# A change to a kernel

A Trainium2 kernel in Tile for eight cores. Each change is traced through the code before it is run; then its result is given, and at the end why.

## The inputs

From the reference program:

~~~python
D_MODEL = 1024
BATCH = 1
SEQ = 1024
DEPTH = 2
GRID_W = 64
CTX_LEN = 256
HEAD_DIM = 64
ROPE_THETA = 10000.0
EPS = 1e-6
ATTN_SCALE = HEAD_DIM ** -0.5
Q_BLOCK = 128
ATT_WIDTH = D_MODEL // 2
ATT_HEADS = ATT_WIDTH // HEAD_DIM
ATT_KV_HEADS = ATT_HEADS // 4
ATT_GROUP = ATT_HEADS // ATT_KV_HEADS
ATT_KV_WIDTH = ATT_KV_HEADS * HEAD_DIM
POOL_WINDOWS = (2, 4, 8, 16)
POOL_WIDTH = D_MODEL // 4
POOL_GROUP_DIM = POOL_WIDTH // len(POOL_WINDOWS)
NA_WIDTH = D_MODEL // 4
NA_HEADS = NA_WIDTH // HEAD_DIM
NA_KH_MAX = 8
NA_KW = 16
MIX_WIDTH = ATT_WIDTH + POOL_WIDTH + NA_WIDTH
IN_SPLITS = (ATT_WIDTH, ATT_KV_WIDTH, ATT_KV_WIDTH, ATT_WIDTH,
             POOL_WIDTH, POOL_WIDTH,
             NA_WIDTH, NA_WIDTH, NA_WIDTH, NA_WIDTH)
IN_OFFSETS = tuple(int(o) for o in np.cumsum((0,) + IN_SPLITS))
IN_WIDTH = IN_OFFSETS[-1]
SPLIT_POINTS = IN_OFFSETS[1:-1]
kernel_name = "hybrid_parallel_heads_diffusion_block"
_drawn_inputs = setup_float32
def setup_float32(seed: int = 0) -> dict:
    key = jax.random.key(0)
    ks = jax.random.split(key, 16)
    f32 = jnp.float32
    n = lambda k, shape: jax.random.normal(k, shape, f32)
    return {
        "x": n(ks[0], (BATCH, SEQ, D_MODEL)),
        "c": n(ks[1], (BATCH, D_MODEL)),
        "ctx": n(ks[2], (BATCH, CTX_LEN, D_MODEL)),
        "c_ctx": n(ks[3], (D_MODEL,)),
        "norm_gain": 1.0 + 0.02 * n(ks[4], (DEPTH, D_MODEL)),
        "w_mod": 0.5 * D_MODEL ** -0.5 * n(ks[5], (DEPTH, D_MODEL, 3 * D_MODEL)),
        "b_mod": 0.02 * n(ks[6], (DEPTH, 3 * D_MODEL)),
        "w_in": D_MODEL ** -0.5 * n(ks[7], (DEPTH, D_MODEL, IN_WIDTH)),
        "att_q_gain": 1.0 + 0.02 * n(ks[8], (DEPTH, HEAD_DIM)),
        "att_k_gain": 1.0 + 0.02 * n(ks[9], (DEPTH, HEAD_DIM)),
        "pool_w": POOL_GROUP_DIM ** -0.5 * n(ks[10], (DEPTH, len(POOL_WINDOWS), POOL_GROUP_DIM, POOL_GROUP_DIM)),
        "pool_scale": 1.0 + 0.02 * n(ks[11], (DEPTH, POOL_WIDTH)),
        "na_q_gain": 1.0 + 0.02 * n(ks[12], (DEPTH, HEAD_DIM)),
        "na_k_gain": 1.0 + 0.02 * n(ks[13], (DEPTH, HEAD_DIM)),
        "na_rpb": 0.1 * n(ks[14], (DEPTH, NA_HEADS, 2 * NA_KH_MAX - 1, 2 * NA_KW - 1)),
        "w_out": MIX_WIDTH ** -0.5 * n(ks[15], (DEPTH, MIX_WIDTH, D_MODEL)),
    }
def setup_float32(seed=0):
    import zlib
    import numpy as np
    out = dict(_drawn_inputs(seed))
    spreads = {}
    factors = {'ctx': 5.203,
     'norm_gain': 8.0,
     'b_mod': 4.77,
     'att_q_gain': 8.0,
     'att_k_gain': 8.0,
     'pool_scale': 8.0,
     'na_q_gain': 8.0,
     'na_k_gain': 8.0,
     'na_rpb': 28.187}
    for name, (base, spread) in spreads.items():
        noise = np.random.default_rng([zlib.crc32(name.encode()), seed]).standard_normal(out[name].shape)
        drawn = base * np.exp(spread * noise) if base else spread * noise
        out[name] = __import__('jax').numpy.asarray(drawn.astype(out[name].dtype))
    for name, factor in factors.items():
        out[name] = (out[name] * factor).astype(out[name].dtype)
    return out
def setup_inputs():
    return {k: jnp.asarray(v).astype(jnp.bfloat16) for k, v in setup_float32(0).items()}
~~~

## The kernel

This version passes the check below.

~~~python
from contextlib import ExitStack
import numpy as np
import concourse.bass as bass
import concourse.tile as tile
from concourse import mybir
F32 = mybir.dt.float32
F16 = mybir.dt.float16
BF = mybir.dt.bfloat16
ACT = mybir.ActivationFunctionType
ALU = mybir.AluOpType
AX = mybir.AxisListType
GROUPS = [list(range(8))]
EPS = 1e-6
NEG = -30000.0
MARGIN = 512
SHIFT = 434
RAWN = SHIFT + 186 + 3 * 465 + 9 * 31 + 64
RPB = 4 * 15 * 31
def input_shard_spec():
    c = ("core_a", "core_b", "hbm")
    return {
        "x": (None, c, None),
        "ctx": (None, c, None),
        "w_mod": (None, None, c),
        "b_mod": (None, c),
    }
def const_table():
    t = np.zeros((128, 512), np.float16)
    t[:, 0:128] = np.eye(128)
    for b in range(2):
        t[64 * b:64 * b + 64, 128 + 64 * b:192 + 64 * b] = 1.0
    for m in range(128):
        if m % 32 < 16:
            t[m + 16, 256 + m] = -1.0
        else:
            t[m - 16, 256 + m] = 1.0
    t[:, 384:512] = np.eye(128)[::-1]
    return t
def core_table():
    t = np.zeros((8, 128, 1280), np.float32)
    d = np.arange(128)
    inv = 10000.0 ** (-((d % 16).astype(np.float64)) / 16.0)
    for c in range(8):
        tok = 128 * c + np.arange(128)
        row, col = tok // 64, tok % 64
        pos = np.where(((d % 64) < 32)[:, None], row[None, :], col[None, :])
        ang = pos * inv[:, None]
        t[c, :, 0:128] = np.cos(ang)
        t[c, :, 128:160] = 1.0
        t[c, :, 160:288] = np.sin(ang)
        for j in range(2):
            for half in range(2):
                w = (2, 4, 8, 16)[2 * j + half]
                ps = slice(64 * half, 64 * half + 64)
                for n, base, seq, off in ((128, 128 * c, 1024, 0), (32, 32 * c, 256, 128)):
                    g = base + np.arange(n)
                    lo = np.maximum(g - w // 2, 0)
                    hi = np.minimum(g + w // 2 - 1, seq - 1)
                    t[c, ps, 320 + 160 * j + off:320 + 160 * j + off + n] = 1.0 / (hi - lo + 1)
        s = min(max(c - 2, 0), 3)
        r = 2 * c + np.arange(128) // 64
        qc = np.arange(128) % 64
        r0 = np.clip(r - 4, 0, 8)
        c0 = np.clip(qc - 8, 0, 48)
        kr = 2 * s + np.arange(640) // 64
        kc = np.arange(640) % 64
        ok = ((kr[None, :] >= r0[:, None]) & (kr[None, :] < r0[:, None] + 8)
              & (kc[None, :] >= c0[:, None]) & (kc[None, :] < c0[:, None] + 16))
        t[c, :, 640:1280] = np.where(ok, 0.0, NEG)[::-1]
    return t.astype(np.float16)
def kernel(tc, ins, outs):
    nc = tc.nc
    with ExitStack() as es:
        Kernel(tc, nc, ins, outs, es).run()
def weave(*lists):
    n = max(len(x) for x in lists)
    done = [0] * len(lists)
    for i in range(n):
        for k, x in enumerate(lists):
            to = (i + 1) * len(x) // n
            for f in x[done[k]:to]:
                f()
            done[k] = to
class Kernel:
    def __init__(self, tc, nc, ins, outs, es):
        self.tc, self.nc, self.ins, self.outs = tc, nc, ins, outs
        self.p = es.enter_context(tc.sbuf_pool(name="per", bufs=1))
        self.w = es.enter_context(tc.sbuf_pool(name="wts", bufs=1))
        self.t = es.enter_context(tc.sbuf_pool(name="tmp", bufs=2))
        self.ps = es.enter_context(tc.psum_pool(name="ps", bufs=1))
    def sm(self, shape, dt=F32):
        return self.ps.tile(shape, dt, name="sm", tag="sm", bufs=3)
    def st(self, shape=(128, 512), dt=F32):
        return self.ps.tile(list(shape), dt, name="st", tag="st", bufs=4)
    def ot(self, shape):
        return self.ps.tile(shape, F32, name="ot", tag="ot", bufs=1)
    def mm(self, out, l, r, start=True, stop=True, skip=False):
        return self.nc.tensor.matmul(out, lhsT=l, rhs=r, start=start, stop=stop, skip_group_check=skip)
    def after(self, inst, dep, sync=True):
        cls = mybir.DependencyClass.Sync if sync else mybir.DependencyClass.NoSync
        self.tc.add_manual_dep(inst.ins, dep.ins.name, mybir.DependencyInfo(cls, mybir.DependencyReason.DATA), reason="order of loads")
    def load_w(self, W, l, names, dep=None):
        nc, w = self.nc, self.w
        wi = self.ins["w_in"][l].rearrange("(j p) n -> p j n", p=128)
        wo = self.ins["w_out"][l]
        span = {"kva": (512, 768), "nk": (2048, 2304), "nv": (2304, 2560), "nq": (1792, 2048), "zb": (1280, 1792), "aq": (0, 512), "ag": (768, 1280), "ng": (2560, 2816)}
        for name in names:
            if name == "o":
                o = w.tile([128, 8, 1024], BF, name="wo", tag="wo")
                ds = [nc.sync.dma_start(out=o[0:64, 0:4, :], in_=wo[0:256, :].rearrange("(i p) n -> p i n", p=64)),
                      nc.sync.dma_start(out=o[64:128, 0:4, :], in_=wo[256:512, :].rearrange("(i p) n -> p i n", p=64)),
                      nc.sync.dma_start(out=o[:, 4:8, :], in_=wo[512:1024, :].rearrange("(j p) n -> p j n", p=128))]
            else:
                a, b = span[name]
                o = w.tile([128, 8, b - a], BF, name=name, tag=name)
                ds = [nc.sync.dma_start(out=o[:], in_=wi[:, :, a:b])]
            W[name] = o
            if dep is not None:
                for d in ds:
                    self.after(d, dep)
    def run(self):
        eng = mybir.EngineType
        with self.tc.manual_schedule(engines={eng.PE, eng.DVE, eng.Activation, eng.Pool}):
            self.body()
    def body(self):
        nc, tc, ins, p = self.nc, self.tc, self.ins, self.p
        nc.scalar.preload_act_table_set("natural_log_exp_and_others")
        CC = p.tile([128, 2, 8], BF, name="CC")
        XN = p.tile([128, 1024], BF, name="XN", tag="XN")
        CN = p.tile([32, 1024], BF, name="CN", tag="CN")
        SRa = p.tile([22, 128], BF, name="SRa")
        SRb = p.tile([12, 128], BF, name="SRb")
        IB = p.tile([128, 128], BF, name="IB")
        self.IB = IB
        CT = p.tile([128, 512], F16, name="CT")
        nc.sync.dma_start(out=IB[:], in_=nc.inline_tensor(np.eye(128).astype(mybir.dt.np(BF)), name="identb")[:, :])
        nc.scalar.dma_start(out=CN[:], in_=ins["ctx"][0])
        nc.gpsimd.dma_start(out=CC[:, 1, :], in_=ins["c_ctx"].rearrange("(p j) -> p j", j=8))
        nc.sync.dma_start(out=XN[:], in_=ins["x"][0])
        nc.scalar.dma_start(out=CC[:, 0, :], in_=ins["c"][0].rearrange("(p j) -> p j", j=8))
        WM = []
        wm = p.tile([128, 8, 512], BF, name="wm0", tag="wm0")
        nc.sync.dma_start(out=wm[:, :, 0:384], in_=ins["w_mod"][0].rearrange("(p j) n -> p j n", j=8))
        WM.append(wm)
        nc.scalar.dma_start(out=SRa[16:22, :], in_=ins["b_mod"].rearrange("l (j p) -> (l j) p", p=128))
        nc.scalar.dma_start(out=CT[:], in_=nc.inline_tensor(const_table(), name="constt")[:, :])
        nc.gpsimd.dma_start(out=SRa[0:16, :], in_=ins["norm_gain"].rearrange("l (j p) -> (l j) p", p=128))
        nc.gpsimd.dma_start(out=SRb[0:4, :], in_=ins["pool_scale"].rearrange("l (j p) -> (l j) p", p=128))
        for i, n in enumerate(("att_q_gain", "att_k_gain", "na_q_gain", "na_k_gain")):
            nc.gpsimd.dma_start(out=SRb[4 + 2 * i:6 + 2 * i, :].rearrange("l (t d) -> l t d", t=2),
                                in_=ins[n][:, :].unsqueeze(1).to_broadcast([2, 2, 64]))
        self.I16, self.BO, self.ROT = CT[:, 0:128], CT[:, 128:256], CT[:, 256:384]
        self.ONE = p.tile([128, 128], BF, name="ONE")
        nc.vector.memset(self.ONE[:], 1.0)
        self.J16 = CT[:, 384:512]
        pid = nc.partition_id()
        self.pid = pid
        self.s = (pid >= 3) + (pid >= 4) + (pid >= 5)
        ctab = nc.inline_tensor(core_table(), name="coret")
        TB = p.tile([128, 1280], F16, name="TB")
        self.COS, self.SIN, self.INV, self.MASK = TB[:, 0:160], TB[:, 160:320], TB[:, 320:640], TB[:, 640:1280]
        W = {}
        self.load_w(W, 0, ["kva"])
        self.epsb = p.tile([128, 1], F32, name="epsb")
        nc.vector.memset(self.epsb[:], EPS)
        self.forty = p.tile([128, 1], F32, name="forty")
        nc.vector.memset(self.forty[:], 40.0)
        self.setup_bufs()
        SC0 = p.tile([128, 2, 8], F32, name="SC0")
        SC = p.tile([128, 8, 2], F16, name="SC")
        nc.scalar.activation(SC0[:], CC[:], ACT.Exp, scale=-1.0)
        nc.vector.tensor_scalar_add(SC0[:], SC0[:], 1.0)
        nc.vector.reciprocal(SC0[:], SC0[:])
        nc.vector.tensor_mul(SC[:].rearrange("p j v -> p v j"), CC[:], SC0[:])
        XT = p.tile([128, 8, 160], F32, name="XT")
        self.XT = XT
        sqs = []
        for g in range(2):
            q = self.st([128, 4, 256], BF)
            for jj in range(4):
                j = 4 * g + jj
                nc.tensor.transpose(q[:, jj, 0:128], XN[:, 128 * j:128 * j + 128], IB[:])
                nc.tensor.transpose(q[:, jj, 128:160], CN[:, 128 * j:128 * j + 128], IB[0:32, 0:32])
            nc.vector.tensor_copy(XT[:, 4 * g:4 * g + 4, :], q[:, :, 0:160])
            sq = self.t.tile([128, 4, 160], BF, name="sqs", bufs=2)
            nc.scalar.activation(sq[:], q[:, :, 0:160], ACT.Square)
            sqs.append(sq)
        SM = p.tile([128, 34], F32, name="SM")
        pt = self.sm([128, 22], BF)
        nc.tensor.transpose(pt[:], SRa[:], IB[0:22, 0:22])
        nc.vector.tensor_copy(SM[:, 0:22], pt[:])
        self.SM = SM
        MG = [self.mod(0, WM[0], SC)]
        self.after(nc.sync.dma_start(out=TB[:], in_=ctab[bass.ds(pid, 1)].rearrange("o p f -> (o p) f")), self.mp)
        self.load_w(W, 0, ["nk", "aq", "nq", "nv", "zb"], self.mp)
        self.SSQ = self.ot([128, 160])
        for j in range(8):
            self.mm(self.SSQ[:], self.ONE[:], sqs[j // 4][:, j % 4, :], j == 0, j == 7)
        pt = self.sm([128, 12], BF)
        nc.tensor.transpose(pt[:], SRb[:], IB[0:12, 0:12])
        nc.vector.tensor_copy(SM[:, 22:34], pt[:])
        nc.vector.tensor_scalar_mul(SM[:, 26:28], SM[:, 26:28], 0.125)
        nc.vector.tensor_scalar_mul(SM[:, 30:32], SM[:, 30:32], 0.125)
        MG.append(None)
        self.W1 = {}
        for l in range(2):
            self.layer(l, W if l == 0 else self.W1, MG, WM, SC)
        self.final()
    def mod(self, l, wm, SC):
        nc, tc, p = self.nc, self.tc, self.p
        q = self.sm([128, 3, 2])
        for cc in range(3):
            for j in range(8):
                self.mm(q[:, cc, :], wm[:, j, cc * 128:cc * 128 + 128], SC[:, j, :], j == 0, j == 7)
        MP = p.tile([128, 6], F32, name=f"MP{l}")
        self.mp = nc.vector.tensor_add(MP[:].rearrange("p (c v) -> p c v", v=2), q[:],
                             self.SM[:, 16 + 3 * l:19 + 3 * l].unsqueeze(2).to_broadcast([128, 3, 2]))
        MG = p.tile([128, 8, 6], F32, name=f"MG{l}")
        with tc.collective(replica_groups=GROUPS, shared_outs=[MG[:]], sems=1, stream=f"m{l}") as cc:
            inc = cc.remote_dma_broadcast_einops(MG[:], MP[:], remote_sem=cc.sems[0], repeat="R p f -> S p R f")
            cc.wait_inc(cc.sems[0], inc, acquire=[MG[:]])
        return MG
    def rstd(self, out, q, n, shape):
        nc = self.nc
        ln = self.t.tile(shape, F32, name="ln" + str(shape[1]))
        nc.scalar.activation(ln[:], q, ACT.Ln, scale=1.0 / n, bias=self.epsb[:, 0:1])
        nc.scalar.activation(out, ln[:], ACT.Exp, scale=-0.5)
    def setup_bufs(self):
        nc, p = self.nc, self.p
        self.KA = [p.tile([128, 8, 160], F16, name=f"KA{i}") for i in range(2)]
        self.QA = [p.tile([128, 4, 128], F16, name=f"QA{i}") for i in range(2)]
        self.QC = [p.tile([128, 4, 32], F16, name=f"QC{i}") for i in range(2)]
        self.KC = [p.tile([128, 256], F16, name=f"KC{i}") for i in range(2)]
        self.KN = [p.tile([128, 2, 896], F16, name=f"KN{i}") for i in range(2)]
        self.QZ = [p.tile([128, 2, 160], F16, name=f"QZ{i}") for i in range(2)]
        self.QM = [p.tile([128, 2, 160], F16, name=f"QM{i}") for i in range(2)]
        for k in range(2):
            o = slice(64, 128) if k == 0 else slice(0, 64)
            for T in (self.KA, self.KC):
                nc.gpsimd.memset(T[k][o], 1.0)
            for T in (self.QA, self.QC, self.QZ, self.QM):
                nc.vector.memset(T[k][o], 0.0)
        self.KP = p.tile([128, 3, 160], F16, name="KP")
        self.VP = p.tile([128, 6, 65], F16, name="VP")
        self.VPc = p.tile([32, 6, 65], F16, name="VPc")
        nc.vector.memset(self.VP[:, :, 64:65], 1.0)
        nc.vector.memset(self.VPc[:, :, 64:65], 1.0)
        self.KG = p.tile([128, 8, 2, 160], F16, name="KG")
        self.VG = p.tile([128, 8, 6, 65], F16, name="VG")
        self.VN = p.tile([128, 5, 4, 65], F16, name="VN")
        self.VC = p.tile([128, 2, 6, 65], F16, name="VC")
        self.Z = p.tile([128, 2, 192], F32, name="Z")
        self.ZE = p.tile([128, 2, 32], F16, name="ZE")
        self.ZG = p.tile([128, 10, 64], F16, name="ZG")
        nc.vector.memset(self.ZG[:, 0, :], 0.0)
        nc.vector.memset(self.ZG[:, 9, :], 0.0)
        self.Vd = [nc.dram_tensor(f"vctx{l}", [256, 390], F16) for l in range(2)]
        PW = p.tile([128, 2, 2, 128], BF, name="PW")
        nc.vector.memset(PW[:], 0.0)
        self.PW = PW
        z = p.tile([1, MARGIN], BF, name="zrow")
        nc.vector.memset(z[:], 0.0)
        self.zrow = z
    def load_small(self):
        nc = self.nc
        for k in range(2):
            nc.gpsimd.memset(self.KN[k][slice(64, 128) if k == 0 else slice(0, 64)], 1.0)
        PW, z = self.PW, self.zrow
        pw = self.ins["pool_w"].rearrange("l (j t) i o -> t i (l j) o", t=2)
        for h in range(2):
            nc.gpsimd.dma_start(out=PW[64 * h:64 * h + 64, :, :, 64 * h:64 * h + 64].rearrange("p l j o -> p (l j) o"), in_=pw[h])
        wd = 2 * MARGIN + 2 * RPB
        self.scr = nc.dram_tensor("rpbs", [1, wd], BF)
        nc.gpsimd.dma_start(out=self.scr[:, 0:MARGIN], in_=z[:])
        nc.gpsimd.dma_start(out=self.scr[:, MARGIN + 2 * RPB:wd], in_=z[:])
        nc.gpsimd.dma_start(out=self.scr[:, MARGIN:MARGIN + 2 * RPB],
                            in_=self.ins["na_rpb"].rearrange("l h a b -> (l h a b)").unsqueeze(0))
    def load_bias(self, dep):
        nc, p = self.nc, self.p
        self.RAW = []
        for l in range(2):
            raw = p.tile([128, RAWN], BF, name=f"braw{l}")
            src = bass.AP(tensor=self.scr, offset=MARGIN + l * RPB + 6 * 31 - 48 - SHIFT, ap=[[31, 2], [1, 64], [1, RAWN]])
            self.after(nc.sync.dma_start(out=raw[:], in_=src), dep)
            self.RAW.append(raw)
    def bias(self, l):
        nc = self.nc
        B = self.p.tile([128, 4, 640], F16, name=f"BIAS{l}")
        e = (self.s - self.pid) * 62 + SHIFT
        r = self.RAW[l]
        for h in range(4):
            win = r[:, bass.ds(e + h * 465, 9 * 31 + 64)]
            src = bass.AP(tensor=win.tensor, offset=win.offset, ap=[win.ap[0], [31, 10], [1, 64]])
            nc.gpsimd.tensor_add(B[:, h, :].rearrange("p (a b) -> p a b", b=64), src, self.MASK.rearrange("p (a b) -> p a b", b=64))
        return B
    def layer(self, l, W, MG, WM, SC):
        nc, tc, p, t = self.nc, self.tc, self.p, self.t
        SM, XT = self.SM, self.XT
        ctxq = l == 0
        TW = 160 if ctxq else 128
        mg = MG[l][:].rearrange("p r (c v) -> p (r c) v", v=2)
        rs = t.tile([128, 160], F32, name="rsx", bufs=1)
        self.rstd(rs[:], self.SSQ[:], 1024, [128, 160])
        Aa = t.tile([128, 8, 2], F32, name="Aa", bufs=1)
        nc.vector.scalar_tensor_tensor(Aa[:], mg[:, 8:16, :], 1.0, SM[:, 8 * l:8 * l + 8].unsqueeze(2).to_broadcast([128, 8, 2]),
                                       op0=ALU.add, op1=ALU.mult)
        H = p.tile([128, 8, 160], F16, name="H")
        if l == 1:
            nc.gpsimd.memset(self.QA[0][64:65], 0.0)
            nc.gpsimd.memset(self.QA[1][0:1], 0.0)
        hn = t.tile([128, 8, 160], F32, name="G", tag="G", bufs=1)
        hc = t.tile([128, 8, 32], F32, name="hc", bufs=1)
        bc = lambda a: a.unsqueeze(2).to_broadcast([128, 4, 32])
        for g in range(2):
            js = slice(4 * g, 4 * g + 4)
            nc.gpsimd.tensor_mul(hc[:, js, :], XT[:, js, 128:160], bc(Aa[:, js, 1]))
        for g in range(4):
            js = slice(2 * g, 2 * g + 2)
            nc.vector.tensor_mul(hn[:, js, 0:128], XT[:, js, 0:128], rs[:, 0:128].unsqueeze(1).to_broadcast([128, 2, 128]))
        rsb = rs[:, 128:160].unsqueeze(1).to_broadcast([128, 4, 32])
        for g in range(2):
            js = slice(4 * g, 4 * g + 4)
            nc.gpsimd.tensor_mul(hc[:, js, :], hc[:, js, :], rsb)
            nc.gpsimd.tensor_add(H[:, js, 128:160], hc[:, js, :], bc(mg[:, js, 1]))
        for j in range(8):
            if j % 2:
                nc.scalar.activation(H[:, j, 0:128], hn[:, j, 0:128], ACT.Identity, scale=Aa[:, j, 0:1], bias=mg[:, j, 0:1])
            else:
                nc.vector.tensor_scalar(H[:, j, 0:128], hn[:, j, 0:128], Aa[:, j, 0:1], mg[:, j, 0:1], op0=ALU.mult, op1=ALU.add)
        def proj(out, wt, tw):
            for j in range(8):
                self.mm(out, wt(j), H[:, j, 0:tw], j == 0, j == 7)
        def proj2(out, w, i, tw):
            for j in range(8):
                for k in range(2):
                    c0 = 64 * i + 256 * k
                    self.mm(out[64 * k:64 * k + 64], w[:, j, c0:c0 + 64], H[:, j, 0:tw], j == 0, j == 7)
        def qknorm(raw, q, tag, sh):
            sq = t.tile([128] + sh, BF, name="sq" + tag, bufs=1)
            nc.scalar.activation(sq[:], raw, ACT.Square)
            f = sq[:].rearrange("p b c f -> p (b c) f") if len(sh) == 3 else sq[:]
            qf = [q[:, b, c, :] for b in range(sh[0]) for c in range(sh[1])] if len(sh) == 3 else [q[:, c, :] for c in range(sh[0])]
            for c, o in enumerate(qf):
                self.mm(o, self.BO, f[:, c, :])
            r = t.tile([128] + sh, F32, name="rs" + tag, bufs=1)
            nc.scalar.activation(r[:], q, ACT.Ln, scale=1.0 / 64, bias=self.epsb[:, 0:1])
            nc.scalar.activation(r[:], r[:], ACT.Exp, scale=-0.5)
            return r
        gcol = {n: SM[:, 26 + 2 * i + l:27 + 2 * i + l] for i, n in enumerate(("aq", "ak", "nq", "nk"))}
        lo, hi, full = slice(0, 64), slice(64, 128), slice(0, 128)
        KA, QA, KN, QZ, QM, QC, KC = self.KA, self.QA, self.KN, self.QZ, self.QM, self.QC, self.KC
        souts = [KA[0][lo], KA[1][hi], self.KG[:], self.VG[:], self.ZG[:, 1:9, :]]
        with tc.collective(replica_groups=GROUPS, shared_outs=souts + [self.Vd[l][:, :]], sems=6, stream=f"l{l}") as cc:
            sem = cc.sems
            qn = t.tile([128, 2, 2, TW], F16, name="qn", bufs=1)
            t1 = t.tile([128, 2, 2, TW], F16, name="rt1", bufs=1)
            t2 = t.tile([128, 2, 2, TW], F16, name="rt2", bufs=1)
            cb = self.COS.unsqueeze(1).to_broadcast([128, 2, 160])[:, :, 0:TW]
            sb = self.SIN.unsqueeze(1).to_broadcast([128, 2, 160])[:, :, 0:TW]
            qq = [self.st([128, 3, 160]) for b in range(2)]
            qs = [self.st([128, 3, 160]) for b in range(2)]
            gate_loads = []
            def q_chunk(b, c):
                if c < 2:
                    proj2(qq[b][:, c, 0:TW], W["aq"], 2 * b + c, TW)
                else:
                    proj(qq[b][:, 2, 0:TW], lambda j: W["nq"][:, j, 128 * b:128 * b + 128], TW)
            def q_norm(b):
                r = qknorm(qq[b][:, :, 0:TW], qs[b][:, :, 0:TW], "q%d" % b, [3, TW])
                gate_loads.append(nc.vector.scalar_tensor_tensor(qn[:, b], qq[b][:, 0:2, 0:TW], gcol["aq"], r[:, 0:2], op0=ALU.mult, op1=ALU.mult))
                nc.vector.tensor_mul(t1[:, b], qn[:, b], cb)
                for k, rows in ((0, lo), (1, hi)):
                    nc.vector.scalar_tensor_tensor(QZ[k][rows, b, 0:TW], qq[b][rows, 2, 0:TW], gcol["nq"][rows], r[rows, 2],
                                                   op0=ALU.mult, op1=ALU.mult)
            def q_rope(b):
                q = self.sm([128, 2, 160])
                for c in range(2):
                    self.mm(q[:, c, 0:TW], self.ROT, qn[:, b, c])
                nc.vector.tensor_mul(t2[:, b], q[:, :, 0:TW], sb)
                for k, rows in ((0, lo), (1, hi)):
                    nc.vector.tensor_add(QA[k][rows, 2 * b:2 * b + 2, :], t1[rows, b, :, 0:128], t2[rows, b, :, 0:128])
            kq = self.sm([128, 1, 160])
            proj(kq[:, 0, :], lambda j: W["kva"][:, j, 0:128], 160)
            kq2 = self.ot([128, 2, 160])
            proj(kq2[:, 0, :], lambda j: W["nk"][:, j, 0:128], 160)
            ks = self.sm([128, 1, 160])
            r = qknorm(kq[:], ks[:], "k", [1, 160])
            proj(kq2[:, 1, :], lambda j: W["nk"][:, j, 128:256], 160)
            q_chunk(0, 0)
            kn = t.tile([128, 160], F16, name="kn", bufs=1)
            nc.vector.scalar_tensor_tensor(kn[:], kq[:, 0, :], gcol["ak"], r[:, 0, :], op0=ALU.mult, op1=ALU.mult)
            kr = self.sm([128, 160])
            self.mm(kr[:], self.ROT, kn[:])
            k1 = t.tile([128, 160], F16, name="kt1", bufs=1)
            k2 = t.tile([128, 160], F16, name="kt2", bufs=1)
            nc.vector.tensor_mul(k1[:], kn[:], self.COS)
            nc.vector.tensor_mul(k2[:], kr[:], self.SIN)
            kadd = nc.vector.tensor_add(self.KP[:, 0, :], k1[:], k2[:])
            i0 = cc.remote_dma_broadcast_einops(KA[0][lo], self.KP[lo, 0, :], remote_sem=sem[0], repeat="R p f -> S p R f")
            i1 = cc.remote_dma_broadcast_einops(KA[1][hi], self.KP[hi, 0, :], remote_sem=sem[1], repeat="R p f -> S p R f")
            q_chunk(0, 1)
            ks = self.sm([128, 2, 160])
            r = qknorm(kq2[:], ks[:], "n", [2, 160])
            nc.vector.scalar_tensor_tensor(self.KP[:, 1:3, :], kq2[:], gcol["nk"], r[:], op0=ALU.mult, op1=ALU.mult)
            i2 = cc.remote_dma_broadcast_einops(self.KG[:], self.KP[:, 1:3, :], remote_sem=sem[2], repeat="R p c f -> S p R c f")
            q_chunk(0, 2)
            q_chunk(1, 0)
            q_norm(0)
            if l == 0:
                self.load_w(W, 0, ["ag", "ng"], gate_loads[0])
            q_chunk(1, 1)
            q_chunk(1, 2)
            vx = self.ot([128, 384])
            for j in range(8):
                self.mm(vx[:, 0:128], H[:, j, 0:128], W["kva"][:, j, 128:256], j == 0, j == 7)
            q_norm(1)
            for j in range(8):
                self.mm(vx[:, 128:384], H[:, j, 0:128], W["nv"][:, j, :], j == 0, j == 7)
            q_rope(0)
            vadd = nc.vector.tensor_copy(self.VP[:, :, 0:64], vx[:].rearrange("p (h d) -> p h d", d=64))
            i3 = cc.remote_dma_broadcast_einops(self.VG[:].rearrange("p r h d -> p r (h d)"), self.VP[:].rearrange("p h d -> p (h d)"),
                                                remote_sem=sem[3], repeat="R p f -> S p R f")
            if l == 0:
                self.load_small()
                self.load_bias(vadd)
            vc = self.sm([32, 384])
            for j in range(8):
                self.mm(vc[:, 0:128], H[:, j, 128:160], W["kva"][:, j, 128:256], j == 0, j == 7)
            q_rope(1)
            for j in range(8):
                self.mm(vc[:, 128:384], H[:, j, 128:160], W["nv"][:, j, :], j == 0, j == 7)
            nc.scalar.copy(self.VPc[:, :, 0:64], vc[:].rearrange("p (h d) -> p h d", d=64))
            i4 = cc.remote_dma_broadcast_einops(self.Vd[l][:, :], self.VPc[:].rearrange("p h d -> p (h d)"),
                                                remote_sem=sem[4], repeat="R p f -> S (R p) f")
            zq = self.ot([128, 2, 160])
            for c in range(2):
                proj(zq[:, c, 0:TW], lambda j: W["zb"][:, j, 128 * c:128 * c + 128], TW)
            Z = self.Z
            zo = self.ZE[:].rearrange("p c (a b) -> p c a b", b=8)
            nc.vector.tensor_copy(zo[:, :, 0:2, :], zq[:, :, 0:128].rearrange("p c (a b) -> p c a b", b=8)[:, :, 0:16:15, :])
            if ctxq:
                nc.vector.tensor_copy(zo[:, :, 2:4, :], zq[:, :, 128:160].rearrange("p c (a b) -> p c a b", b=8)[:, :, 0:4:3, :])
            nc.scalar.copy(Z[:, :, 8:136], zq[:, :, 0:128])
            if ctxq:
                nc.scalar.copy(Z[:, :, 152:184], zq[:, :, 128:160])
            i5 = cc.remote_dma_broadcast_einops(self.ZG[:, 1:9, :], self.ZE[:].rearrange("p c f -> p (c f)"), remote_sem=sem[5],
                                                repeat="R p f -> S p R f")
            cc.wait_inc(sem[0], i0, acquire=[KA[0][lo]])
            cc.wait_inc(sem[1], i1, acquire=[KA[1][hi]])
            cc.wait_inc(sem[2], i2, acquire=[self.KG[:]])
            cc.wait_inc(sem[3], i3, acquire=[self.VG[:]])
            cc.wait_inc(sem[4], i4, acquire=[self.Vd[l][:, :]])
            cc.wait_inc(sem[5], i5, acquire=[self.ZG[:, 1:9, :]])
        s = self.s
        for k, rows in ((0, lo), (1, hi)):
            kcc = nc.gpsimd.tensor_copy(KC[k][rows, :].rearrange("p (r f) -> p r f", r=8), KA[k][rows, :, 128:160])
        for k, rows in ((0, lo), (1, hi)):
            nc.gpsimd.tensor_copy(KN[k][rows, :, 0:640].rearrange("p c (r f) -> p r c f", r=5),
                                  self.KG[rows, bass.ds(s, 5), :, 0:128])
            nc.gpsimd.tensor_copy(KN[k][rows, :, 640:896].rearrange("p c (r f) -> p r c f", r=8),
                                  self.KG[rows, :, :, 128:160])
        vcd = nc.sync.dma_start(out=self.VC[:].rearrange("p c h d -> p c (h d)"), in_=self.Vd[l][:, :].rearrange("(c p) f -> p c f", p=128))
        if l == 0:
            self.load_w(W, 0, ["o"], vcd)
            wm = p.tile([128, 8, 384], BF, name="wm1")
            self.after(nc.sync.dma_start(out=wm[:], in_=self.ins["w_mod"][1].rearrange("(p j) n -> p j n", j=8)), vcd)
            WM.append(wm)
            self.load_w(self.W1, 1, ["kva", "nk", "aq", "nq", "nv", "zb", "ag", "ng"], vcd)
        G = t.tile([128, 8, 160], F32, name="G", tag="G", bufs=1)
        GE = t.tile([128, 8, 160], F32, name="GE", bufs=1)
        SG = t.tile([128, 8, 160], BF, name="SG", bufs=1)
        gq = {}
        def gate(c):
            if c % 3 == 0:
                gq[c // 3] = self.st([128, 3, 160])
            o = gq[c // 3][:, c % 3, 0:TW]
            if c < 4:
                proj2(o, W["ag"], c, TW)
            elif c < 6:
                proj(o, lambda j: W["zb"][:, j, 256 + 128 * (c - 4):384 + 128 * (c - 4)], TW)
            else:
                proj(o, lambda j: W["ng"][:, j, 128 * (c - 6):128 * (c - 6) + 128], TW)
        def gate_evac(b):
            n = 3 if b < 2 else 2
            nc.scalar.activation(GE[:, 3 * b:3 * b + n, 0:TW], gq[b][:, 0:n, 0:TW], ACT.Relu, bias=self.forty[:, 0:1])
            nc.scalar.copy(G[:, 3 * b:3 * b + n, 0:TW], gq[b][:, 0:n, 0:TW])
        def silu():
            g, e = G[:, :, 0:TW], GE[:, :, 0:TW]
            return [lambda: nc.scalar.activation(e, e, ACT.Exp, scale=-1.0, bias=self.forty[:, 0:1]),
                    lambda: nc.scalar.activation(e, e, ACT.Ln, bias=1.0),
                    lambda: nc.scalar.activation(e, e, ACT.Exp, scale=-1.0),
                    lambda: nc.gpsimd.tensor_mul(SG[:, :, 0:TW], g, e)]
        if ctxq:
            for b in range(2):
                for k, rows in ((0, lo), (1, hi)):
                    nc.gpsimd.tensor_add(QC[k][rows, 2 * b:2 * b + 2, :], t1[rows, b, :, 128:160], t2[rows, b, :, 128:160])
        for k, rows in ((0, lo), (1, hi)):
            nc.gpsimd.tensor_copy(QM[k][rows, :, 0:TW], QZ[k][rows, :, 0:TW])
        nc.gpsimd.tensor_copy(self.VN[:], self.VG[:, bass.ds(s, 5), 2:6, :])
        if l == 0:
            self.BIAS = [self.bias(0)]
        self.B = self.BIAS[l]
        MIX = t.tile([128, 8, 160], BF, name="MIX", bufs=1)
        self.SG, self.MIX = SG, MIX
        self.ON = t.tile([128, 4, 2, 64], F16, name="ON", bufs=1)
        m0, aug0 = self.att_max(0)
        m1, aug1 = self.att_max(1)
        mn, augn = self.na_max()
        A = self.att_pv(0)
        S = silu()
        weave(m0, [lambda c=c: gate(c) for c in range(6)])
        gate_evac(0)
        weave(m1[:2])
        aug0()
        gate_evac(1)
        gate(6)
        gate(7)
        gate_evac(2)
        pool_out = self.pool_branch(l, Z, SG, MIX, ctxq)
        if l == 0:
            self.BIAS.append(self.bias(1))
        weave(m1[2:], A[:3] + S[:1] + A[3:5] + S[1:2] + A[5:7])
        aug1()
        weave(mn[:3], A[7:] + S[2:])
        A = self.att_pv(1)
        C = self.ctx_attention(SG, MIX) if ctxq else []
        weave(mn[3:], A[:7], C[:3])
        augn()
        weave(A[7:], C[3:])
        pool_out()
        if l == 0:
            MG[1] = self.mod(1, WM[1], SC)
        q = self.sm([128, 4, 128], F16)
        for i in range(4):
            nc.tensor.transpose(q[:, i, :], self.ON[:, i].rearrange("p k d -> p (k d)"), self.I16)
        nc.vector.tensor_mul(MIX[:, 0:4, 0:128], q[:], SG[:, 0:4, 0:128])
        y = []
        def out_mm(n, order, first, last):
            if n % 3 == 0 and first:
                y.append(self.sm([128, 3, 160]))
            for a, j in enumerate(order):
                self.mm(y[n // 3][:, n % 3, 0:TW], W["o"][:, j, 128 * n:128 * n + 128], MIX[:, j, 0:TW],
                        first and n % 3 == 0 and a == 0, last and a == len(order) - 1, skip=True)
        self.na_attention(SG, MIX, [lambda n=n: out_mm(n, (4, 5, 0, 1, 2, 3), True, False) for n in range(6)])
        if l == 0:
            self.SSQ = self.ot([128, 160])
            yc = t.tile([128, 8, 32], F32, name="yc", bufs=1)
        else:
            self.XO = p.tile([128, 8, 128], BF, name="XO", tag="XN")
        for n in range(6):
            out_mm(n, (6, 7), False, True)
        for n in range(6, 8):
            out_mm(n, (4, 5, 0, 1, 2, 3, 6, 7), True, True)
        for n0 in (0, 3, 6):
            m = min(3, 8 - n0)
            yb = y[n0 // 3]
            if l == 0:
                nc.scalar.copy(yc[:, n0:n0 + m, :], yb[:, 0:m, 128:160])
                nc.gpsimd.tensor_mul(yc[:, n0:n0 + m, :], yc[:, n0:n0 + m, :], mg[:, 16 + n0:16 + n0 + m, 1].unsqueeze(2).to_broadcast([128, m, 32]))
                nc.gpsimd.tensor_add(XT[:, n0:n0 + m, 128:160], XT[:, n0:n0 + m, 128:160], yc[:, n0:n0 + m, :])
            for i in range(m):
                n = n0 + i
                dst = self.XO[:, n, :] if l == 1 else XT[:, n, 0:128]
                nc.vector.scalar_tensor_tensor(dst, yb[:, i, 0:128], mg[:, 16 + n, 0:1], XT[:, n, 0:128], op0=ALU.mult, op1=ALU.add)
        if l == 0:
            for n0 in (0, 3, 6):
                m = min(3, 8 - n0)
                sq = t.tile([128, 3, 160], BF, name="sqx", bufs=2)
                nc.scalar.activation(sq[:, 0:m, :], XT[:, n0:n0 + m, :], ACT.Square)
                for i in range(m):
                    self.mm(self.SSQ[:], self.ONE[:], sq[:, i, :], n0 + i == 0, n0 + i == 7)
        if l == 0:
            self.load_w(self.W1, 1, ["o"])
    def att_max(self, k):
        nc, t = self.nc, self.t
        mrow = (slice(64, 65), slice(0, 1))[k]
        QA, KA = self.QA[k], self.KA[k]
        MX = t.tile([128, 4, 3], F32, name="MX", bufs=2)
        NM = t.tile([128, 4], F16, name="NM", bufs=2)
        def half(i, h):
            q = self.sm([128, 512])
            self.mm(q[:], QA[:, i, :], KA[:, 4 * h:4 * h + 4, 0:128])
            nc.vector.tensor_reduce(MX[:, i, h:h + 1], q[:], axis=AX.X, op=ALU.max)
        def ctx(ip):
            q = self.sm([128, 2, 256])
            for ii in range(2):
                self.mm(q[:, ii, :].rearrange("p (r f) -> p r f", f=32), QA[:, 2 * ip + ii, :], KA[:, :, 128:160])
            nc.vector.tensor_reduce(MX[:, 2 * ip:2 * ip + 2, 2:3], q[:], axis=AX.X, op=ALU.max)
        def negmax():
            nc.vector.tensor_reduce(NM[:], MX[:], axis=AX.X, op=ALU.max, negate=True)
        def aug():
            q = self.sm([128, 4, 128])
            for i in range(4):
                self.mm(q[mrow, i, :], NM[:, i:i + 1], self.I16)
            nc.scalar.copy(QA[mrow], q[mrow])
        u = [lambda i=i, h=h: half(i, h) for i in range(4) for h in range(2)]
        return u + [lambda: ctx(0), lambda: ctx(1), negmax], aug
    def att_pv(self, k):
        nc, t = self.nc, self.t
        QA, KA, KC = self.QA[k], self.KA[k], self.KC[k]
        O = self.ot([128, 4, 65])
        PT = []
        def score(cp):
            P = t.tile([128, 2, 512], F16, name="PT", bufs=3)
            for b in range(2):
                S = self.st()
                ch = 2 * cp + b
                lt = KA[:, ch, 0:128] if ch < 8 else KC[:, 128 * (ch - 8):128 * (ch - 8) + 128]
                self.mm(S[:], lt, QA[:])
                nc.scalar.activation(P[:, b, :], S[:], ACT.Exp)
            PT.append(P)
        def pv(cp):
            for b in range(2):
                ch = 2 * cp + b
                v = self.VG[:, ch, k, :] if ch < 8 else self.VC[:, ch - 8, k, :]
                for i in range(4):
                    self.mm(O[:, i, :], PT[cp][:, b, 128 * i:128 * i + 128], v, ch == 0 and i == 0, ch == 9, skip=True)
        def norm():
            rc = t.tile([128, 4], F32, name="rc")
            nc.vector.reciprocal(rc[:], O[:, :, 64])
            nc.vector.tensor_mul(self.ON[:, :, k, :], O[:, :, 0:64], rc[:].unsqueeze(2).to_broadcast([128, 4, 64]))
        u = [lambda: score(0)]
        for cp in range(1, 5):
            u += [lambda cp=cp: score(cp), lambda cp=cp: pv(cp - 1)]
        return u + [lambda: pv(4), norm]
    def pool_branch(self, l, Z, SG, MIX, ctxq):
        nc, t = self.nc, self.t
        pid = self.pid
        ze = self.ZG[:].rearrange("p r (c f) -> p r c f", c=2)
        nc.gpsimd.tensor_copy(Z[:, :, 0:8], ze[:, bass.ds(pid, 1), :, 8:16].rearrange("p o c f -> p (o c) f"))
        nc.gpsimd.tensor_copy(Z[:, :, 136:144], ze[:, bass.ds(pid + 2, 1), :, 0:8].rearrange("p o c f -> p (o c) f"))
        if ctxq:
            nc.gpsimd.tensor_copy(Z[:, :, 144:152], ze[:, bass.ds(pid, 1), :, 24:32].rearrange("p o c f -> p (o c) f"))
            nc.gpsimd.tensor_copy(Z[:, :, 184:192], ze[:, bass.ds(pid + 2, 1), :, 16:24].rearrange("p o c f -> p (o c) f"))
        S = [t.tile([128, 2, 192], F32, name=f"S{i}", bufs=1) for i in range(4)]
        nc.gpsimd.tensor_add(S[0][:, :, 1:192], Z[:, :, 0:191], Z[:, :, 1:192])
        nc.gpsimd.tensor_add(S[1][:, :, 2:191], S[0][:, :, 1:190], S[0][:, :, 3:192])
        nc.gpsimd.tensor_add(S[2][:, 1, 4:189], S[1][:, 1, 2:187], S[1][:, 1, 6:191])
        nc.gpsimd.tensor_add(S[3][:, 1, 8:185], S[2][:, 1, 4:181], S[2][:, 1, 12:189])
        PL = t.tile([128, 2, 160], F16, name="PL", bufs=1)
        PF = t.tile([128, 2, 160], F32, name="PF", bufs=1)
        inv = self.INV.rearrange("p (c f) -> p c f", c=2)
        spans = [(8, 0, 128)] + ([(152, 128, 32)] if ctxq else [])
        for zo, o, n in spans:
            for c in range(2):
                for h in range(2):
                    rows = slice(64 * h, 64 * h + 64)
                    nc.gpsimd.tensor_mul(PF[rows, c, o:o + n], S[2 * c + h][rows, c, zo:zo + n], inv[rows, c, o:o + n])
            nc.gpsimd.tensor_sub(PL[:, :, o:o + n], PF[:, :, o:o + n], Z[:, :, zo:zo + n])
        tw = 160 if ctxq else 128
        def finish():
            q = self.sm([128, 2, 160])
            for c in range(2):
                self.mm(q[:, c, 0:tw], self.PW[:, l, c, :], PL[:, c, 0:tw])
            for c in range(2):
                nc.vector.scalar_tensor_tensor(MIX[:, 4 + c, 0:tw], q[:, c, 0:tw], self.SM[:, 22 + 2 * l + c:23 + 2 * l + c],
                                               SG[:, 4 + c, 0:tw], op0=ALU.mult, op1=ALU.mult)
        return finish
    def ctx_attention(self, SG, MIX):
        nc, t = self.nc, self.t
        QC, KC, KN, QZ, QM = self.QC, self.KC, self.KN, self.QZ, self.QM
        rows2 = (slice(0, 64), slice(64, 128))
        mrow = (slice(64, 65), slice(0, 1))
        NC = t.tile([128, 3], F16, name="NCm", bufs=1)
        P1 = t.tile([128, 2, 2, 128], F16, name="P1", bufs=1)
        P2 = t.tile([128, 4, 2, 32], F16, name="P2", bufs=1)
        OC = t.tile([128, 2, 2, 64], F16, name="OC", bufs=1)
        rc = t.tile([128, 3], F32, name="rcc", bufs=1)
        def maxes():
            q = self.sm([128, 2, 256])
            for k in range(2):
                self.mm(q[:, k, :], QC[k][:].rearrange("p i f -> p (i f)"), KC[k][:])
            nc.vector.tensor_reduce(NC[:, 0:2], q[:], axis=AX.X, op=ALU.max, negate=True)
            q = self.sm([128, 256])
            for h in range(4):
                self.mm(q[32 * h:32 * h + 32, :], QZ[h % 2][:, h // 2, 128:160], KN[h % 2][:, h // 2, 640:896])
            nc.vector.tensor_reduce(NC[:, 2:3], q[:], axis=AX.X, op=ALU.max, negate=True)
        def augs():
            for k in range(2):
                q = self.sm([128, 2, 128])
                self.mm(q[mrow[k], 0, :], NC[:, k:k + 1], self.I16)
                self.mm(q[mrow[k], 1, :], NC[:, 2:3], self.I16)
                nc.vector.tensor_copy(QC[k][mrow[k]], q[mrow[k], 0, :].rearrange("p (i f) -> p i f", i=4))
                nc.vector.tensor_copy(QM[k][mrow[k], :, 128:160],
                                      q[mrow[k], 1, :].rearrange("p (j t f) -> p j t f", j=2, t=2)[:, :, k, :])
        def score1():
            q = self.sm([128, 2, 2, 128])
            for k in range(2):
                for c in range(2):
                    self.mm(q[:, k, c, :], KC[k][:, 128 * c:128 * c + 128], QC[k][:])
            nc.scalar.activation(P1[:], q[:], ACT.Exp)
        def score2():
            q = self.sm([128, 4, 2, 32])
            for h in range(4):
                for c in range(2):
                    self.mm(q[:, h, c, :], KN[h % 2][:, h // 2, 640 + 128 * c:768 + 128 * c], QM[h % 2][:, h // 2, 128:160])
            nc.scalar.activation(P2[:], q[:], ACT.Exp)
        def pv1():
            O = self.sm([128, 2, 65])
            for k in range(2):
                for c in range(2):
                    self.mm(O[:, k, :], P1[:, k, c, :], self.VC[:, c, k, :], c == 0, c == 1)
            nc.vector.reciprocal(rc[:, 0:2], O[:, :, 64])
            nc.vector.tensor_mul(OC[:, 0], O[:, :, 0:64], rc[:, 0:2].unsqueeze(2).to_broadcast([128, 2, 64]))
        def pv2():
            O = self.sm([128, 65])
            for h in range(4):
                for c in range(2):
                    self.mm(O[32 * h:32 * h + 32, :], P2[:, h, c, :], self.VC[:, c, 2 + h, :], c == 0, c == 1)
            nc.vector.reciprocal(rc[:, 2:3], O[:, 64:65])
            for d in range(2):
                nc.vector.tensor_scalar_mul(OC[:, 1, d, :], O[:, 0:64], rc[:, 2:3])
        def mix():
            q = self.sm([128, 2, 128], F16)
            for a in range(2):
                nc.tensor.transpose(q[:, a, :], OC[:, a].rearrange("p k d -> p (k d)"), self.I16)
            nc.vector.tensor_mul(MIX[:, 0:4, 128:160], q[:, 0, :].rearrange("p (i f) -> p i f", i=4), SG[:, 0:4, 128:160])
            for k in range(2):
                nc.vector.tensor_mul(MIX[rows2[k], 6:8, 128:160], q[rows2[k], 1, :].rearrange("p (j t f) -> p j t f", j=2, t=2)[:, :, k, :],
                                     SG[rows2[k], 6:8, 128:160])
        return [maxes, augs, score1, score2, pv1, pv2, mix]
    def na_max(self):
        nc, t = self.nc, self.t
        KN, QZ, QM, B = self.KN, self.QZ, self.QM, self.B
        mrow = (slice(64, 65), slice(0, 1))
        MX = t.tile([128, 4, 2], F32, name="MXN", bufs=1)
        NM = t.tile([128, 4], F16, name="NMN", bufs=1)
        def first(h):
            k, j = h % 2, h // 2
            q = self.sm([128, 512])
            self.mm(q[:], QZ[k][:, j, 0:128], KN[k][:, j, 0:512], True, False)
            self.mm(q[:], self.J16, B[:, h, 0:512], False, True)
            nc.vector.tensor_reduce(MX[:, h, 0:1], q[:], axis=AX.X, op=ALU.max)
        def second(h):
            k, j = h % 2, h // 2
            q = self.sm([128, 384])
            self.mm(q[:], QZ[k][:, j, 0:128], KN[k][:, j, 512:896], True, False, skip=True)
            self.mm(q[:, 0:128], self.J16, B[:, h, 512:640], False, True, skip=True)
            nc.vector.tensor_reduce(MX[:, h, 1:2], q[:], axis=AX.X, op=ALU.max)
        def negmax():
            nc.vector.tensor_reduce(NM[:], MX[:], axis=AX.X, op=ALU.max, negate=True)
        def aug():
            for k in range(2):
                q = self.sm([128, 2, 128])
                for j in range(2):
                    self.mm(q[mrow[k], j, :], NM[:, 2 * j + k:2 * j + k + 1], self.I16)
                nc.scalar.copy(QM[k][mrow[k], :, 0:128], q[mrow[k]])
        return [f for h in range(4) for f in (lambda h=h: first(h), lambda h=h: second(h))] + [negmax], aug
    def na_attention(self, SG, MIX, fill):
        nc, t = self.nc, self.t
        KN, QZ, QM, B = self.KN, self.QZ, self.QM, self.B
        O = self.ot([128, 4, 65])
        PT = []
        def score(h):
            k, j = h % 2, h // 2
            S = [self.st(), self.st()]
            for c in range(7):
                o = S[c // 4][:, 128 * (c % 4):128 * (c % 4) + 128]
                self.mm(o, KN[k][:, j, 128 * c:128 * c + 128], QM[k][:, j, 0:128], True, c >= 5)
                if c < 5:
                    self.mm(o, B[:, h, 128 * c:128 * c + 128], self.J16, False, True)
            P = t.tile([128, 2, 512], F16, name="PT", bufs=3)
            P = P[:].rearrange("p b f -> p (b f)")
            nc.scalar.activation(P[:, 0:512], S[0][:], ACT.Exp)
            nc.scalar.activation(P[:, 512:896], S[1][:, 0:384], ACT.Exp)
            PT.append(P)
        def pv(h):
            for c in range(7):
                v = self.VN[:, c, h, :] if c < 5 else self.VC[:, c - 5, 2 + h, :]
                self.mm(O[:, h, :], PT[h][:, 128 * c:128 * c + 128], v, c == 0, c == 6)
        score(0)
        score(1)
        fill[0]()
        for h in range(2, 4):
            pv(h - 2)
            score(h)
            fill[h - 1]()
        pv(2)
        pv(3)
        rc = t.tile([128, 4], F32, name="rcn", bufs=1)
        nc.vector.reciprocal(rc[:], O[:, :, 64])
        ON = t.tile([128, 4, 64], F16, name="ONN", bufs=1)
        nc.vector.tensor_mul(ON[:], O[:, :, 0:64], rc[:].unsqueeze(2).to_broadcast([128, 4, 64]))
        for f in fill[3:]:
            f()
        q = self.st([128, 2, 128], F16)
        for j in range(2):
            nc.tensor.transpose(q[:, j, :], ON[:, 2 * j:2 * j + 2].rearrange("p k d -> p (k d)"), self.I16)
        nc.vector.tensor_mul(MIX[:, 6:8, 0:128], q[:], SG[:, 6:8, 0:128])
    def final(self):
        nc, tc, p = self.nc, self.tc, self.p
        YO = p.tile([128, 1024], BF, name="YO", tag="CN")
        OG = [(self.w, self.p)[h].tile([128, 8, 512], BF, name=f"OG{h}", tag=("aq", "wm0")[h]) for h in range(2)]
        out = self.outs[0][0].rearrange("(r p) f -> p r f", p=128)
        with tc.collective(replica_groups=GROUPS, shared_outs=[OG[0][:], OG[1][:]], sems=2, stream="out") as cc:
            incs = []
            for h in range(2):
                q = self.sm([128, 4, 128], BF)
                for j in range(4):
                    nc.tensor.transpose(q[:, j, :], self.XO[:, 4 * h + j, :], self.IB[:])
                c0 = 512 * h
                nc.scalar.copy(YO[:, c0:c0 + 512], q[:].rearrange("p a b -> p (a b)"))
                incs.append(cc.remote_dma_broadcast_einops(OG[h][:], YO[:, c0:c0 + 512], remote_sem=cc.sems[h],
                                                           repeat="R p f -> S p R f"))
            for h in range(2):
                c0 = 512 * h
                cc.wait_inc(cc.sems[h], incs[h], acquire=[OG[h][:]])
        for h in range(2):
            c0 = 512 * h
            nc.sync.dma_start(out=out[:, :, c0:c0 + 512], in_=OG[h][:])
~~~

## The check

Each version is built for the chip and then run in the instruction-level simulator with its race detector on. The run must end, and the outputs must be finite and agree with the reference within bounds. A version can fail by a data race, a semaphore race, a deadlock, NaN or inf, wrong values, a read of memory that it has not written, or a refusal by the build. The simulator fills memory that was never written with NaN and refuses most reads of bytes that still belong to an earlier tile. Tile gives a tile its slot at its first write; tiles of one tag take their slots in the order in which the code first writes them, while other ready work may be reordered; a deadlock over slots is found when the kernel is built.

## Change 1, to the kernel above

~~~diff
--- before.py
+++ after.py
@@ -3,6 +3,7 @@
 import concourse.bass as bass
 import concourse.tile as tile
 from concourse import mybir
+from concourse.replica_groups import get_cc_xor_peer_info
 F32 = mybir.dt.float32
 F16 = mybir.dt.float16
 BF = mybir.dt.bfloat16
@@ -789,22 +790,28 @@
         nc.vector.tensor_mul(MIX[:, 6:8, 0:128], q[:], SG[:, 6:8, 0:128])
     def final(self):
         nc, tc, p = self.nc, self.tc, self.p
-        YO = p.tile([128, 1024], BF, name="YO", tag="CN")
-        OG = [(self.w, self.p)[h].tile([128, 8, 512], BF, name=f"OG{h}", tag=("aq", "wm0")[h]) for h in range(2)]
         out = self.outs[0][0].rearrange("(r p) f -> p r f", p=128)
-        with tc.collective(replica_groups=GROUPS, shared_outs=[OG[0][:], OG[1][:]], sems=2, stream="out") as cc:
-            incs = []
-            for h in range(2):
-                q = self.sm([128, 4, 128], BF)
-                for j in range(4):
-                    nc.tensor.transpose(q[:, j, :], self.XO[:, 4 * h + j, :], self.IB[:])
-                c0 = 512 * h
-                nc.scalar.copy(YO[:, c0:c0 + 512], q[:].rearrange("p a b -> p (a b)"))
-                incs.append(cc.remote_dma_broadcast_einops(OG[h][:], YO[:, c0:c0 + 512], remote_sem=cc.sems[h],
-                                                           repeat="R p f -> S p R f"))
-            for h in range(2):
-                c0 = 512 * h
-                cc.wait_inc(cc.sems[h], incs[h], acquire=[OG[h][:]])
-        for h in range(2):
-            c0 = 512 * h
-            nc.sync.dma_start(out=out[:, :, c0:c0 + 512], in_=OG[h][:])
+        YO = [p.tile([128, 256], BF, name=f"YO{h}") for h in range(4)]
+        OG = [self.w.tile([128, 8, 256], BF, name=f"OG{h}", tag=("kva", "nk", "nv", "nq")[h]) for h in range(4)]
+        for h in range(4):
+            q = self.st([128, 2, 128], BF)
+            for j in range(2):
+                nc.tensor.transpose(q[:, j, :], self.XO[:, 2 * h + j, :], self.IB[:])
+            nc.scalar.copy(YO[h][:], q[:].rearrange("p a b -> p (a b)"))
+            nc.sync.dma_start(out=out[:, 0, 256 * h:256 * h + 256], in_=YO[h][:])
+        with tc.collective(replica_groups=GROUPS, shared_outs=[o[:] for o in OG], sems=4, stream="out") as cc:
+            for arm in tc.SwitchCoreId([mybir.EngineType.Pool, mybir.EngineType.SP]):
+                node = arm.node_id_4
+                me = arm.logical % 8
+                base = arm.logical - me
+                if me == 0:
+                    cc.wait_entry_barrier(synchronizes=[o[:] for o in OG])
+                    total = sum(get_cc_xor_peer_info(base + r, r, node_id_4=node).peer_dma_mask.bit_count() for r in range(1, 8))
+                    for h in range(4):
+                        cc.wait_inc(cc.sems[h], total, acquire=[OG[h][:]])
+                        nc.sync.dma_start(out=out[:, 1:8, 256 * h:256 * h + 256], in_=OG[h][:, 1:8, :])
+                else:
+                    to = get_cc_xor_peer_info(arm.logical, me, node_id_4=node)
+                    for h in range(4):
+                        cc.remote_dma(OG[h][:, me, :], YO[h][:], remote_sem=cc.sems[h], pid=to.peer_pid,
+                                      routing_id=to.peer_routing_id, dma_engine_mask=to.peer_dma_mask)
~~~

### Trace

1. The diff in order.
   - Import: adds `get_cc_xor_peer_info`.
   - Removed from `final`: `YO` on tag "CN", two `OG` tiles on tags "aq" and "wm0", the broadcast to all cores on two semaphores, its two `wait_inc` calls, and two full output DMAs.
   - Added tiles: four `YO{h}` [128,256] BF in `p`, and four `OG{h}` [128,8,256] BF in `w` on tags "kva", "nk", "nv", "nq".
   - Added first loop: `st` PSUM tiles [128,2,128] BF, two transposes each, a scalar copy, and a DMA to `out[:, 0, ...]`.
   - Added collective: four semaphores and a `SwitchCoreId` on Pool and SP. Core 0 waits and stores slots 1 to 7; cores 1 to 7 each send four remote DMAs.

2. Tags and sizes. "kva" spans (512,768), "nk" (2048,2304), "nv" (2304,2560) and "nq" (1792,2048), all 256 wide. Each weight tile is 8*256*2 = 4096 bytes per partition, and so is each `OG{h}`, so no slot grows. The four `YO{h}` add 4*512 = 2048 bytes. "CN" keeps its 2048 bytes and "wm0" its 8192 because `CN` and `wm0` still use them. Growth is 2 KiB per partition. This is small and gives no ground for a refusal.

3. Do the `OG` slots still belong to layer 1 weights when peers write them? `load_w(self.W1, 1, ["kva", "nk", "aq", "nq", "nv", "zb", "ag", "ng"], vcd)` fills these tags a second time. Their last readers are the layer 1 projections: `W["kva"]` and `W["nv"]` in `vx` and, last, `vc`; `W["nk"]` in `kq2`; `W["nq"]` in `q_chunk`. All come well before `final`. Locally Tile releases each tile after its accessors. The remote side needs a cross-core order: core 0 may lag while core 7 sends. The `OG` views are in `shared_outs`, and core 0 calls `cc.wait_entry_barrier(synchronizes=[o[:] for o in OG])`. The same collective form let peers write reused tags "aq" and "wm0" before. How `remote_dma` waits for readiness is not printed; the declared buffers are what order it.

4. First loop, h = 0, 2 and 3. h = 0 transposes `XO[:, 0, :]` and `XO[:, 1, :]` into q slots 0 and 1 and copies 256 columns to `YO[0]`, then out columns 0:256. h = 2 takes XO 4 and 5, columns 512:768. h = 3 takes XO 6 and 7, columns 768:1024. All eight blocks are covered once. `XO[:, n, :]` is written for n = 0..7 by `scalar_tensor_tensor` with l == 1, so every byte has a writer.

5. PSUM. q holds 2*128*2 = 512 bytes in an `st` slot of one bank, with four buffers, so h = 0..3 fill four slots. The previous `st` users are the scores and the ON transpose in `na_attention`, all read by ScalarE or VectorE before the last residual. The `y` tiles sit on `sm`, another tag. The output type matches the BF input and identity, and unit-step even runs that start on a 4-byte boundary place each element at its own address under the Trainium skill's PSUM page. ScalarE reads PSUM legally, and two live tiles never share a bank.

6. Semaphore count. Sender r calls `get_cc_xor_peer_info(arm.logical, me)` with logical = base + r and me = r, which targets base. The receiver sums `get_cc_xor_peer_info(base + r, r, ...)` for r = 1..7. The arguments agree term by term, so the masks agree. Sender 1 adds its mask's bit count to `sems[0]`, sender 4 and sender 7 likewise; each sends exactly once per h. The sum is met only when all seven have completed, so a sum over shared increments cannot be reached early. Separate `sems[h]` keep chunks apart. That closes both a short and an excess count.

7. Is `OG[h][:, 0, :]` read unwritten? No sender has me = 0, so slot 0 is never filled. The read is `OG[h][:, 1:8, :]`, and slots 1 to 7 each have a sender of [128,256] from `YO[h]`. The acquire on `OG[h][:]` precedes the SP store in program text, so that store depends on the wait.

8. Senders' source. `YO[h]` is written by ScalarE, then read by the local output DMA and the remote DMA. Both only read, and no later tile takes a YO slot, since each has its own name. The reuse of "CN" by `YO` is gone.

9. Output regions on core 0. `out[:, 0, c]` covers rows 0:128 and `out[:, 1:8, c]` rows 128:1024; they are disjoint, so no DRAM write race arises. With r as the row block, slot me holds tokens 128*me onward, matching the sharding in `core_table` if logical order is the token order, as the `% 8` arithmetic takes it.

10. Other cores. Core 5 stores its tokens 640:768 in rows 0:128 of its `out` and never writes rows 128:1024. If each core's copy is compared, it would be wrong or unwritten. If all cores shared one buffer, seven cores would race on row 0, yet the earlier code had all eight cores writing the entire `out`, which unsynchronised would already be overlapping writes. So the copies are per core. Which copy is compared is not printed; the explicit `me == 0` branch is consistent with the first core's copy being the result.

11. Hang. Core 0 waits on peers; the peers wait on nothing from core 0 but entry readiness, which core 0 gives on entering. Senders have no `wait_inc`. No cycle is seen.

12. Weighing. Counts, shapes, tags and slots agree. The riskiest new access is the remote write into the reused weight slots of core 0, closed by `shared_outs` and the entry barrier. The remaining doubt is the unwritten rows on cores 1 to 7, which would matter only if those copies are checked. The forecast is a pass.

Verdict before the run: it passes the check (chance of passing: 69 in 100).

### Result

The version passed the check.

## Why change 1 passed

A near version read memory that it had not written, or went out of bounds:

~~~text
concourse.bass_interp.WorkerFailure: Worker process crashed during simulation: 2 (exit code 1), 4 (exit code 1), 5 (exit code 1), 6 (exit code 1)
Worker 2 raised RuntimeError: Attempt to read data for sbuf tensor OG0_2251 (id: 201) accessed memory that's potentially conflicting with
- kva_585 (line 116, id: 84)
(The other workers' errors are in this exception's `raised`, and on stderr.)
~~~

From that version to this one:

~~~diff
--- before.py
+++ after.py
@@ -791,4 +791,5 @@
     def final(self):
         nc, tc, p = self.nc, self.tc, self.p
+        out = self.outs[0][0].rearrange("(r p) f -> p r f", p=128)
         YO = [p.tile([128, 256], BF, name=f"YO{h}") for h in range(4)]
         OG = [self.w.tile([128, 8, 256], BF, name=f"OG{h}", tag=("kva", "nk", "nv", "nq")[h]) for h in range(4)]
@@ -798,7 +799,7 @@
                 nc.tensor.transpose(q[:, j, :], self.XO[:, 2 * h + j, :], self.IB[:])
             nc.scalar.copy(YO[h][:], q[:].rearrange("p a b -> p (a b)"))
-        out = self.outs[0][0].rearrange("(r p) f -> p r f", p=128)
+            nc.sync.dma_start(out=out[:, 0, 256 * h:256 * h + 256], in_=YO[h][:])
         with tc.collective(replica_groups=GROUPS, shared_outs=[o[:] for o in OG], sems=4, stream="out") as cc:
-            for arm in tc.SwitchCoreId([mybir.EngineType.Pool]):
+            for arm in tc.SwitchCoreId([mybir.EngineType.Pool, mybir.EngineType.SP]):
                 node = arm.node_id_4
                 me = arm.logical % 8
@@ -809,4 +810,5 @@
                     for h in range(4):
                         cc.wait_inc(cc.sems[h], total, acquire=[OG[h][:]])
+                        nc.sync.dma_start(out=out[:, 1:8, 256 * h:256 * h + 256], in_=OG[h][:, 1:8, :])
                 else:
                     to = get_cc_xor_peer_info(arm.logical, me, node_id_4=node)
@@ -814,6 +816,2 @@
                         cc.remote_dma(OG[h][:, me, :], YO[h][:], remote_sem=cc.sems[h], pid=to.peer_pid,
                                       routing_id=to.peer_routing_id, dma_engine_mask=to.peer_dma_mask)
-        for h in range(4):
-            c0 = 256 * h
-            nc.sync.dma_start(out=out[:, 0, c0:c0 + 256], in_=YO[h][:])
-            nc.sync.dma_start(out=out[:, 1:8, c0:c0 + 256], in_=OG[h][:, 1:8, :])
~~~

The place most easily broken is the read of `OG[h]`. Its four tags, "kva", "nk", "nv" and "nq", held layer 1 weights, and only core 0 receives anything in them.

In this version the read `nc.sync.dma_start(out=out[:, 1:8, ...], in_=OG[h][:, 1:8, :])` stands in the `me == 0` arm, after `cc.wait_inc(cc.sems[h], total, acquire=[OG[h][:]])`. The `wait_inc` call itself only declares a count; this later read of an acquired buffer waits for it. The total sums one mask per sender over r = 1 to 7, with the same arguments each sender uses, so all seven blocks have landed. Slot 0, which nobody sends, is not read: core 0 stores its own block from `YO[h]`.

The near version put that read after the arms, where all eight cores ran it. Workers 2, 4, 5 and 6 crashed; worker 2 read `OG0_2251` where the bytes still belonged to `kva_585`, since on that core no peer had written `OG[0]`. The check's rule refuses such a read. SP joined `SwitchCoreId` together with the `nc.sync` store now inside the arm.

Before the remote writes, `shared_outs` covers core 0's old weight tiles.

On a chip. No chip run of this version is shown, and a pass in the simulator leaves that open.

The trace in hindsight. The forecast was right. Step 7 decided it: it saw that `OG[h][:, 1:8, :]` has a sender for each slot and that the store depends on the acquire, though it did not say that the `me == 0` arm keeps cores 1 to 7, which receive nothing, from reading. Steps 4 and 6 recount correctly: eight blocks of 128 columns, seven senders.

Step 3 is false where "The same collective form let peers write reused tags": the passing kernel used `remote_dma_broadcast_einops` to every core, with no entry barrier call and no `remote_dma` to one peer.

Step 10 miscounts in "seven cores would race on row 0": the first loop stands before the arms, so all eight cores run its store to rows 0:128. It also guessed that the first core's copy is the result. The pass settles that rows 128:1024 left unwritten by cores 1 to 7 do not fail the check. Steps 3 and 11 rested on unprinted readiness behaviour of the collective.

To carry over. When a broadcast to all cores becomes a gather to one, check that every read of the gathered buffer stands only on the receiving core, after its acquire, and leaves out the slot nobody sends.
